# A change to a kernel

A Trainium2 kernel in Tile. Each change is traced through the code before it is run; then its result is given, and at the end why.

## The inputs

From the reference program:

~~~python
D_MODEL = 1024
BATCH = 1
SEQ = 512
DEPTH = 2
CTX_LEN = 256
GRID_W = 64
FOURIER_WIDTH = D_MODEL // 4
N_FOURIER_HEADS = 4
FOURIER_HEAD_DIM = FOURIER_WIDTH // N_FOURIER_HEADS
V_HEAD_DIM = 64
QK_NOPE_DIM = 64
QK_ROPE_DIM = 32
QK_HEAD_DIM = QK_NOPE_DIM + QK_ROPE_DIM
N_MLA_HEADS = (D_MODEL - FOURIER_WIDTH) // V_HEAD_DIM
MLA_WIDTH = N_MLA_HEADS * V_HEAD_DIM
Q_LORA_RANK = 384
KV_LORA_RANK = 128
MIX_WIDTH = FOURIER_WIDTH + MLA_WIDTH
IN_PROJ_WIDTH = FOURIER_WIDTH + Q_LORA_RANK + KV_LORA_RANK + QK_ROPE_DIM
D_FF = 2816
CONV_WIDTH = 3
ROPE_THETA = 10000.0
NORM_EPS = 1e-6
Q_BLOCK = 128
SOFTMAX_SCALE = QK_HEAD_DIM ** -0.5
N_MOD = 6
kernel_name = "hybrid_fourier_mla_convffn_dit"
_drawn_inputs = setup_inputs
def setup_inputs(seed: int = 0) -> dict:
    key = jax.random.key(seed)
    ks = jax.random.split(key, 24)
    f32 = jnp.float32
    def nrm(k, shape, scale):
        return jax.random.normal(k, shape, f32) * scale
    def gain(k, shape):
        return 1.0 + 0.02 * jax.random.normal(k, shape, f32)
    L, D = DEPTH, D_MODEL
    return {
        "x": jax.random.normal(ks[0], (BATCH, SEQ, D), f32),
        "c": jax.random.normal(ks[1], (BATCH, D), f32),
        "ctx": jax.random.normal(ks[2], (BATCH, CTX_LEN, D), f32),
        "c_ctx": jax.random.normal(ks[3], (D,), f32),
        "w_ada": nrm(ks[4], (L, D, N_MOD * D), 0.5 * D ** -0.5),
        "b_ada": nrm(ks[5], (L, N_MOD * D), 0.02),
        "g_mix": gain(ks[6], (L, D)),
        "w_in": nrm(ks[7], (L, D, IN_PROJ_WIDTH), D ** -0.5),
        "w_fourier": nrm(ks[8], (L, FOURIER_WIDTH, FOURIER_WIDTH), FOURIER_WIDTH ** -0.5),
        "b_fourier": nrm(ks[9], (L, FOURIER_WIDTH), 0.02),
        "g_q_a": gain(ks[10], (L, Q_LORA_RANK)),
        "w_q_b": nrm(ks[11], (L, Q_LORA_RANK, N_MLA_HEADS * QK_HEAD_DIM), Q_LORA_RANK ** -0.5),
        "g_kv_a": gain(ks[12], (L, KV_LORA_RANK)),
        "w_kv_b": nrm(ks[13], (L, KV_LORA_RANK, N_MLA_HEADS * (QK_NOPE_DIM + V_HEAD_DIM)), KV_LORA_RANK ** -0.5),
        "w_out": nrm(ks[14], (L, MIX_WIDTH, D), MIX_WIDTH ** -0.5),
        "g_ffn": gain(ks[15], (L, D)),
        "w_up": nrm(ks[16], (L, D, 2 * D_FF), D ** -0.5),
        "w_dw": nrm(ks[17], (L, CONV_WIDTH, 2 * D_FF), CONV_WIDTH ** -0.5),
        "b_dw": nrm(ks[18], (L, 2 * D_FF), 0.02),
        "w_down": nrm(ks[19], (L, D_FF, D), D_FF ** -0.5),
        "g_final": gain(ks[20], (D,)),
    }
def setup_inputs(seed=0):
    import zlib
    import numpy as np
    out = dict(_drawn_inputs(seed))
    spreads = {}
    factors = {'ctx': 4.223,
     'g_mix': 8.0,
     'b_fourier': 8.0,
     'g_q_a': 8.0,
     'g_kv_a': 8.0,
     'g_ffn': 6.201,
     'b_dw': 6.966,
     'g_final': 2.95}
    for name, (base, spread) in spreads.items():
        noise = np.random.default_rng([zlib.crc32(name.encode()), seed]).standard_normal(out[name].shape)
        drawn = base * np.exp(spread * noise) if base else spread * noise
        out[name] = __import__('jax').numpy.asarray(drawn.astype(out[name].dtype))
    for name, factor in factors.items():
        out[name] = (out[name] * factor).astype(out[name].dtype)
    return out
~~~

## The kernel

This version passes the check below. Parts that the changes do not touch are left out, as marked.

~~~python
from contextlib import ExitStack
import numpy as np
import concourse.bass as bass
from concourse import mybir
from concourse.masks import make_identity
F32 = mybir.dt.float32
F32R = mybir.dt.float32r
AF = mybir.ActivationFunctionType
ALU = mybir.AluOpType
AX = mybir.AxisListType
DRAM = bass.MemoryType.DRAM
PSUM = bass.MemoryType.PSUM
P = 128
D = 1024
KD = D // P
NL, NC, NT = 512, 256, 768
DEPTH = 2
# ... lines 18 to 20 left out
ROPE = 32
QK = 96
NH = 12
NPAIR = NH // 2
QR = 384
D_FF = 2816
NFF = D_FF // P
EPS = 1e-6
SM_SCALE = float(QK ** -0.5)
THETA = 10000.0
# ... lines 31 to 38 stand in the diff
    return ap.bitcast(F32)
def bc(ap, n):
    return ap.unsqueeze(len(ap.shape)).to_broadcast(list(ap.shape) + [n])
class Emit:
    def __init__(self, ctx, tc, A):
        self.tc, self.nc, self.A = tc, tc.nc, A
        nc = self.nc
        e = ctx.enter_context
        self.cp = e(tc.tile_pool(name="cp", bufs=1))
        self.sb = e(tc.tile_pool(name="sb", bufs=1))
# ... lines 49 to 74 stand in the diff
            nc.scalar.copy(out=h, in_=x)
        elif heng == "dve":
            nc.vector.tensor_copy(out=h, in_=x)
        else:
            nc.gpsimd.tensor_scalar(out=h, in0=x, scalar1=1.0, scalar2=1.0, op0=ALU.mult, op1=ALU.mult)
        eng = nc.vector if leng == "dve" else nc.gpsimd
        eng.tensor_tensor(out=l, in0=x, in1=f(h), op=ALU.subtract)
    def mm3(self, out, w, x, start, stop):
        mm = self.nc.tensor.matmul
        (wh, wl), (xh, xl) = w, x
        mm(out, wh, xh, start=start, stop=False)
        mm(out, wh, xl, start=False, stop=False)
        mm(out, wl, xh, start=False, stop=stop)
    def consts(self):
        nc, A = self.nc, self.A
        cp = self.cp
        self.cc = cp.tile([P, KD, 2], F32, name="cc")
        nc.sync.dma_start(out=self.cc, in_=A["c2"])
        self.sc = cp.tile([P, KD, 32], F32, name="sc")
        nc.vector.memset(self.sc, 0.0)
        nc.scalar.activation(out=self.sc[:, :, 0:2], in_=self.cc, func=AF.Silu)
        self.vec = []
        self.mod = []
        self.A1 = []
        self.A2 = []
        self.gq = []
        for l in range(DEPTH):
            self.vec.append(cp.tile([P, NVEC], F32, name=f"vec{l}"))
            self.mod.append(cp.tile([P, 48, 2], F32, name=f"mod{l}"))
            self.A1.append(cp.tile([P, KD, 2], F32, name=f"a1_{l}"))
            self.A2.append(cp.tile([P, KD, 2], F32, name=f"a2_{l}"))
            self.gq.append(cp.tile([P, 3], F32, name=f"gq{l}"))
        nc.sync.dma_start(out=self.vec[0], in_=A["vec"][0])
        self.ident = cp.tile([P, P], F32, name="ident")
        make_identity(nc, self.ident)
# ... lines 110 to 112 left out
        nc.vector.memset(self.sel, 0.0)
        for g in range(4):
            nc.vector.memset(self.sel[32 * g:32 * g + 1, :], 1.0)
    def late_consts(self):
        nc, A, cp = self.nc, self.A, self.cp
        self.rope = cp.tile([P, 2, NL], F32, name="rope")
        nc.sync.dma_start(out=self.rope, in_=A["rope"])
        nc.sync.dma_start(out=self.vec[1], in_=A["vec"][1])
        self.gfin = cp.tile([P, KD], F32, name="gfin")
# ... lines 122 to 150 stand in the diff
        acc, nk, i = st
        g = i % 4
        n = sq.shape[-1]
        self.nc.tensor.matmul(acc[32 * g:32 * g + 32, :n], self.ones, sq, start=i < 4, stop=i + 4 >= nk)
        st[2] += 1
    def stat_end(self, st, cnt, n):
# ... lines 157 to 168 stand in the diff
        nc.vector.scalar_tensor_tensor(out=u, in0=s, scalar=-0.5 / cnt, in1=u, op0=ALU.mult, op1=ALU.mult)
        nc.vector.scalar_tensor_tensor(out=y, in0=u, scalar=1.5, in1=y, op0=ALU.add, op1=ALU.mult)
        return y
    def norm_apply(self, x, rstd, seg, a, b, s, H):
        nc = self.nc
        lo, hi = seg
        n = hi - lo
        for k in range(KD):
            v = self.t("p")[:, :n]
            nc.vector.scalar_tensor_tensor(out=v, in0=x[k][:, lo:hi], scalar=a[:, k, s:s + 1], in1=rstd, op0=ALU.mult, op1=ALU.mult)
            h, l = H[k]
            nc.scalar.activation(out=h[:, lo:hi], in_=v, func=AF.Identity, bias=b[:, k, s:s + 1])
            nc.vector.scalar_tensor_tensor(out=l[:, lo:hi], in0=v, scalar=b[:, k, s:s + 1], in1=f(h)[:, lo:hi], op0=ALU.add, op1=ALU.subtract)
    def norm_x(self, x, seg):
        lo, hi = seg
        st = self.stat_begin(KD)
        for k in range(KD):
            self.sq_add(st, x[k][:, lo:hi])
        return self.stat_end(st, D, hi - lo)
    def sq_add(self, st, xk):
        sq = self.t("p")[:, :xk.shape[-1]]
        self.nc.scalar.activation(out=sq, in_=xk, func=AF.Square)
        self.stat_add(st, sq)
    def hl(self, tag):
        return self.t(tag, F32R), self.t(tag, F32R)
    def xs(self, p, lo, hi):
# ... lines 195 to 272 stand in the diff
            for i, r in enumerate(raws):
                h, l = outs[i]
                nc.vector.scalar_tensor_tensor(out=r[:, lo:hi], in0=r[:, lo:hi], scalar=g[:, i:i + 1], in1=y, op0=ALU.mult, op1=ALU.mult)
# ... lines 276 to 284 stand in the diff
        nc.vector.tensor_tensor(out=raw[:, :NL], in0=raw[:, :NL], in1=sh[:, :NL], op=ALU.add)
    def fourier(self, l, U, segs, mix):
        nc, A = self.nc, self.A
# ... lines 288 to 294 stand in the diff
            half = n // 2 + 2
            tabs = []
            src = A["dft_l"] if lo == 0 else A["dft_x"]
# ... lines 298 to 304 stand in the diff
            AB = []
            for i in range(tt):
# ... lines 307 to 313 stand in the diff
            for kt in range(2):
                ev, od = self.sm(), self.sm()
                for part, acc in ((0, ev), (1, od)):
                    c0 = kt * 256 + part * P
                    for i in range(tt):
                        self.mm3(acc[:, :half], self.xs(AB[i], c0, c0 + P), (tabs[i][0][:, part, :], tabs[i][1][:, part, :]), i == 0, i == tt - 1)
                hf = n // 2
                raw = self.t("p")[:, :n]
                od_s = self.t("p")[:, :half]
                nc.scalar.copy(out=od_s, in_=od[:, :half])
                nc.vector.tensor_tensor(out=raw[:, 0:hf + 1], in0=ev[:, 0:hf + 1], in1=od_s[:, 0:hf + 1], op=ALU.add)
                nc.vector.tensor_tensor(out=raw[:, n - 1:hf:-1], in0=ev[:, 1:hf], in1=od_s[:, 1:hf], op=ALU.subtract)
                h, lw = fT[kt]
                self.split(h[:, lo:hi], lw[:, lo:hi], raw)
        for m in range(2):
            w = self.weight(A["w_four"][l, m], 2, heng="pool", leng="pool")
# ... lines 330 to 336 stand in the diff
            nc.scalar.activation(out=h[:, :hi], in_=b[:, :hi], func=AF.Identity, bias=bias)
            nc.vector.scalar_tensor_tensor(out=lw[:, :hi], in0=b[:, :hi], scalar=bias, in1=f(h)[:, :hi], op0=ALU.add, op1=ALU.subtract)
    def attention(self, l, o, segs, mix, fillers):
# ... lines 340 to 349 stand in the diff
                nc.vector.tensor_tensor(out=lw[r, :], in0=kr[r, :], in1=f(h)[r, :], op=ALU.subtract)
# ... lines 351 to 365 stand in the diff
                h, lw = dst[j]
                src = b[64 * j:64 * j + 64, :n]
                nc.scalar.copy(out=h[0:64, :n], in_=src)
                nc.vector.tensor_tensor(out=lw[0:64, :n], in0=src, in1=f(h)[0:64, :n], op=ALU.subtract)
        ropeq = {}
        def project(p):
# ... lines 372 to 384 stand in the diff
                w = self.weight(A["w_q"][l, NPAIR + p // 2], 3, heng="pool", leng="pool")
# ... lines 386 to 395 stand in the diff
                ropeq["t"] = (rh, rl)
            for j in range(2):
                q0 = 32 * (2 * (p % 2) + j)
                for s in range(2):
                    nc.gpsimd.dma_start(out=Q[p][j][s][64:96, :nq], in_=ropeq["t"][s][q0:q0 + 32, :nq])
        def scores(p, qt):
            q0 = qt * P
            Pn = []
            k0, nk = (0, NT) if q0 < NL else (NL, NC)
            for j in range(2):
                kh, kl = K[2 * (p % 2) + j]
                qh, ql = Q[p][j]
                if nk == NT:
                    b = self.big()
                    ranges = ((0, 512), (512, 768))
                else:
                    b = self.sm()
                    ranges = ((0, 256),)
                for lo, hi in ranges:
                    self.mm3(b[:, lo:hi], (qh[:QK, q0:q0 + P], ql[:QK, q0:q0 + P]), (kh[:QK, k0 + lo:k0 + hi], kl[:QK, k0 + lo:k0 + hi]), True, True)
                st = self.sb.tile([P, 4], F32, name=self.nm("st"), tag="st", bufs=6)
                nc.vector.tensor_reduce(out=st[:, 0:1], in_=b[:, :nk], axis=AX.X, op=ALU.max, negate=True)
                e = self.t("p")
                nc.scalar.activation(out=e[:, :nk], in_=b[:, :nk], func=AF.Exp, bias=st[:, 0:1], accum_out=st[:, 1:2])
                nc.vector.reciprocal(out=st[:, 2:3], in_=st[:, 1:2])
                nc.gpsimd.tensor_scalar(out=e[:, :nk], in0=e[:, :nk], scalar1=st[:, 2:3], scalar2=1.0, op0=ALU.mult, op1=ALU.mult)
                Pn.append(e)
            return p, qt, Pn, k0 // P, nk // P
        def av(u):
            p, qt, Pn, t0, nt = u
# ... lines 426 to 432 stand in the diff
                    for i in range(i0, i1):
                        nc.tensor.transpose(out=tp[:, (i - i0) * P:(i - i0 + 1) * P], in_=Pn[j][:, i * P:(i + 1) * P], identity=self.ident)
                    eng = nc.scalar.copy if i0 == 0 else nc.vector.tensor_copy
                    eng(out=pt[:, i0 * P:i1 * P], in_=tp[:, :(i1 - i0) * P])
                PT.append(pt)
            acc = self.sm()
            for i in range(nt):
                for j in range(2):
                    hd = (2 * p + j) * HD
                    nc.tensor.matmul(acc[64 * j:64 * j + 64, :P], V[t0 + i][:, hd:hd + HD], PT[j][:, i * P:(i + 1) * P], start=i == 0, stop=i == nt - 1)
            h, lw = mix[2 + p]
# ... lines 444 to 467 stand in the diff
            for (lo, hi), src in zip(segs, srcs):
                self.nc.sync.dma_start(out=x[k][:, lo:hi], in_=src[:, k, :])
        return x
    def strm(self, lo):
        return 0 if lo < NL else 1
    def w_out(self, l, mix, x, segs):
        nc = self.nc
        rstds = []
        for lo, hi in segs:
            n = hi - lo
            s = self.strm(lo)
            st = self.stat_begin(KD)
            for m in range(KD):
# ... lines 481 to 515 stand in the diff
            nc.vector.tensor_tensor(out=ys[1][:, :nt], in0=ys[0][:, :nt], in1=ys[1][:, :nt], op=ALU.mult)
            h, lw = self.t("q", F32R), self.t("k", F32R)
            self.split(h[:, :nt], lw[:, :nt], ys[1][:, :nt])
            G[i] = (h, lw)
        def down(g0, g1, dsegs, last):
            outs = []
            for sg in dsegs:
                lo, hi = sg[0][0], sg[-1][1]
                st = self.stat_begin(KD) if last else None
                for m in range(KD):
                    w = self.weight(self.A["w_down"][l, m, :, g0:g1, :], g1 - g0)
                    for s0, s1 in sg:
# ... lines 528 to 534 stand in the diff
                        if last:
                            self.sq_add(st, xm)
                if last:
                    outs.append(self.stat_end(st, D, hi - lo))
            return outs
        nxt = 0
# ... lines 541 to 547 stand in the diff
            if lastg:
                while fillers:
                    fillers.pop(0)()
                return down(g0, g1, [[s] for s in segs], True)
            down(g0, g1, [streams], False)
# ... lines 553 to 562 stand in the diff
            first = l == 0
            segs = [LAT, CTX] if first else [LAT]
            H = [self.hl("H") for _ in range(KD)]
            for s, sg in enumerate((LAT, CTX)):
                self.norm_apply(x, rstd[s], sg, self.A1[l], self.mod[l][:, 0:8, :], s, H)
            if not first:
                spill = self.dr.tile([P, KD, NL], F32, name="spill")
                for k in range(KD):
# ... lines 571 to 592 stand in the diff
    ang = 2.0 * np.pi * (i % n) / n
    sc = 1.0 / np.sqrt(n)
    t = np.stack([np.cos(ang) * sc, np.sin(ang) * sc], axis=1)
    t[:, :, n // 2 + 1:] = 0.0
    return t.astype(np.float32).reshape(n // P, P, 2, half)
def hl_const(t):
    h = ((t.view(np.uint32) + np.uint32(0x800)) & np.uint32(0xFFFFF000)).view(np.float32)
    return np.ascontiguousarray(np.stack([h, t - h]))
def shape_constants():
    k = np.arange(HD)
    ang = 2.0 * np.pi * ((k[:, None] * k[None, :]) % HD) / HD
    c = np.zeros((P, 256), np.float64)
    for g in range(2):
        s = slice(64 * g, 64 * g + 64)
        c[s, 64 * g:64 * g + 64] = np.cos(ang) / np.sqrt(HD)
        c[s, 128 + 64 * g:192 + 64 * g] = -np.sin(ang) / np.sqrt(HD)
    rows = NL // GRID_W
    nf = ROPE // 4
    inv = np.float32(THETA) ** (-np.arange(nf, dtype=np.float32) / np.float32(nf))
    r = np.repeat(np.arange(rows, dtype=np.float32), GRID_W)
    q = np.tile(np.arange(GRID_W, dtype=np.float32), rows)
    a = np.concatenate([r[:, None] * inv, q[:, None] * inv], axis=-1).astype(np.float32)
    cos, sin = np.cos(a.astype(np.float64)).T, np.sin(a.astype(np.float64)).T
    rope = np.stack([np.concatenate([cos, cos]), np.concatenate([-sin, sin])], axis=1)
    rope = np.tile(rope, (4, 1, 1)).astype(np.float32)
    return {
        "dft_l": hl_const(dft_tables(NL)),
        "dft_x": hl_const(dft_tables(NC)),
        "dft_c": hl_const(c.astype(np.float32)),
        "rope": np.ascontiguousarray(rope),
    }
def mtiles(w, k):
    n = w.shape[-1] // P
    return w.reshape(DEPTH, k, P, n, P).transpose(0, 3, 2, 1, 4)
def feat(v):
    return v.reshape(-1, P).T
def layout(i):
    i = {k: np.asarray(v) for k, v in i.items()}
    a = shape_constants()
# ... lines 632 to 642 stand in the diff
    q = i["w_q_b"].reshape(DEPTH, QR, NH, QK)
    q = np.concatenate([q[..., :64].reshape(DEPTH, QR, 768), q[..., 64:].reshape(DEPTH, QR, 384)], axis=-1)
# ... lines 645 to 651 stand in the diff
    a["w_down"] = mtiles(i["w_down"], NFF)
    a["g_final"] = feat(i["g_final"])
    return {k: np.ascontiguousarray(v) for k, v in a.items()}
def kernel(**inputs):
    import concourse.bacc as bacc
    import concourse.tile as tile
    from concourse.bass_utils import run_bass_kernel_spmd
    arrays = layout(inputs)
    nc = bacc.Bacc("TRN2", target_bir_lowering=False, num_devices=1)
    A = {}
    for name, v in arrays.items():
        A[name] = nc.dram_tensor(f"in_{name}", v.shape, mybir.dt.from_np(v.dtype), kind="ExternalInput").ap()
    A["out"] = nc.dram_tensor("out_0", (P, KD, NL), F32, kind="ExternalOutput").ap()
    with tile.TileContext(nc) as tc, ExitStack() as ctx:
        Emit(ctx, tc, A).program()
    r = run_bass_kernel_spmd(nc, [{f"in_{k}": v for k, v in arrays.items()}], core_ids=[0])
    o = r.results[0]["out_0"]
    return np.ascontiguousarray(o.transpose(2, 1, 0).reshape(1, NL, D))
~~~

## The check

Each version is built for the chip and then run in the instruction-level simulator with its race detector on. The run must end, and the outputs must be finite and agree with the reference within bounds. A version can fail by a data race, a semaphore race, a deadlock, NaN or inf, wrong values, a read of memory that it has not written, or a refusal by the build. The simulator fills memory that was never written with NaN and refuses most reads of bytes that still belong to an earlier tile. Tile gives a tile its slot at its first write; tiles of one tag take their slots in the order in which the code first writes them, while other ready work may be reordered; a deadlock over slots is found when the kernel is built. The race detector takes semaphore waits and drains, with what follows from them, as order. Queue order serves between TensorE's matmuls and transposes, except in the row-tile case below; on another engine it does not order a compute instruction's write after an earlier compute instruction's read, whatever the distance. It also counts as data races, when nothing orders them, two engines on one PSUM bank and 32-partition quadrant, reads included; two matmuls from different row tiles of one tiling mode into one bank and quadrant; and two Pool instructions in which different Q7 cores both read or both write the same 16 partitions, the cores being counted from each operand's start partition. A wait on an engine's compute instruction covers its earlier compute instructions. Most reads of SBUF or PSUM bytes last written under another tensor's name are refused, padding included.

## Change 1, to the kernel above

~~~diff
--- before.py
+++ after.py
@@ -31,8 +31,9 @@
 LAT = (0, NL)
 CTX = (NL, NT)
 FULL = (0, NT)
-V_BADA, V_GMIX, V_GFFN, V_GQ, V_GKV, V_BF, V_DW, V_BDW = 0, 48, 56, 64, 67, 68, 70, 202
-NVEC = 246
+V_BADA, V_GMIX, V_GFFN, V_GQ, V_GKV, V_BF = 0, 48, 56, 64, 67, 68
+NVEC = 70
+V_DW, V_BDW, NDW = 0, 132, 176
 NF = 258
 NFC = 130
 def f(ap):
@@ -49,26 +50,30 @@
         self.ps = e(tc.tile_pool(name="ps", bufs=1, space=PSUM))
         self.dr = e(tc.tile_pool(name="dr", bufs=1, space=DRAM))
         self.uid = 0
-        nc.scalar.preload_act_table_set("natural_log_exp_and_others") if False else None
     def nm(self, s):
         self.uid += 1
         return f"{s}_{self.uid}"
-    SLOTS = {"H": 16, "x": 8, "q": 8, "k": 8, "v": 6, "p": 4, "t": 4, "wr": 3, "wh": 2, "wl": 2, "R": 1}
+    SLOTS = {"H": 16, "x": 8, "q": 8, "k": 8, "v": 6, "p": 9, "wr": 3, "wh": 4, "wl": 4}
     def t(self, tag, dt=F32, shape=None):
         return self.sb.tile(shape or [P, NT], dt, name=self.nm(tag), tag=tag, bufs=self.SLOTS[tag])
     def big(self):
         return self.ps.tile([P, 1024], F32, name=self.nm("big"), tag="big", bufs=2)
     def sm(self):
         return self.ps.tile([P, 512], F32, name=self.nm("sm"), tag="sm", bufs=4)
-    def weight(self, src, nk, m=P, heng="act", leng="dve"):
-        nc = self.nc
-        raw = self.t("wr", F32, [P, nk * m])
-        wh = self.t("wh", F32R, [P, nk * m])
-        wl = self.t("wl", F32R, [P, nk * m])
+    def weight(self, src, nk, m=P, heng="act", leng="dve", tags=("wh", "wl")):
+        nc = self.nc
+        raw = self.t("wr", F32, [P, nk, m])
         nc.sync.dma_start(out=raw, in_=src)
-        self.split(wh, wl, raw, heng, leng)
-        v = lambda w: w.rearrange("p (k m) -> p k m", k=nk)
-        return v(wh), v(wl)
+        step = max(1, 512 // m)
+        parts = []
+        for i, k0 in enumerate(range(0, nk, step)):
+            k1 = min(nk, k0 + step)
+            wh = self.t(tags[0], F32R, [P, k1 - k0, m])
+            wl = self.t(tags[1], F32R, [P, k1 - k0, m])
+            pick = lambda e: e if isinstance(e, str) else e[i % len(e)]
+            self.split(wh, wl, raw[:, k0:k1, :], pick(heng), pick(leng))
+            parts.append((wh, wl))
+        return [(parts[k // step][0][:, k % step, :], parts[k // step][1][:, k % step, :]) for k in range(nk)]
     def split(self, h, l, x, heng="act", leng="dve"):
         nc = self.nc
         if heng == "act":
@@ -122,29 +127,33 @@
         nc.sync.dma_start(out=self.gfin, in_=A["g_final"])
         for l in range(DEPTH):
             nc.vector.tensor_scalar(out=self.gq[l], in0=self.vec[l][:, V_GQ:V_GQ + 3], scalar1=SM_SCALE, scalar2=None, op0=ALU.mult)
-    def ada(self, l, ch):
+    def ada(self, l, ch, tags):
         nc = self.nc
         ws = []
-        for j in range(4):
-            w = self.t("wr", F32, [P, 2, 512])
-            nc.sync.dma_start(out=w, in_=self.A["w_ada"][l, ch, :, 2 * j:2 * j + 2, :])
+        for k in range(KD):
+            w = self.t(tags[k % len(tags)], F32, [P, 512])
+            nc.sync.dma_start(out=w, in_=self.A["w_ada"][l, ch, k])
             ws.append(w)
-        acc = self.sm()
-        for k in range(KD):
-            g = k % 4
-            nc.tensor.matmul(acc[32 * g:32 * g + 32, :], self.sc[:, k, :], ws[k // 2][:, k % 2, :], start=k < 4, stop=k >= 4)
-        r = self.t("R", F32, [P, 512])
-        nc.scalar.copy(out=r, in_=acc)
-        tp = self.sm()
-        for q in range(4):
-            nc.tensor.transpose(out=tp[:, q * P:(q + 1) * P], in_=r[:, q * P:(q + 1) * P], identity=self.ident)
-        m = self.mod[l][:, 4 * ch:4 * ch + 4, :]
-        view = tp.rearrange("p (q j s) -> p q s j", q=4, j=4)[:, :, 0:2, :]
-        nc.vector.tensor_reduce(out=m, in_=view, axis=AX.X, op=ALU.add)
-        nc.vector.tensor_tensor(out=m, in0=m, in1=bc(self.vec[l][:, V_BADA + 4 * ch:V_BADA + 4 * ch + 4], 2), op=ALU.add)
-        if ch in (3, 9):
-            c0, a, v = (8, self.A1[l], V_GMIX) if ch == 3 else (32, self.A2[l], V_GFFN)
-            nc.vector.scalar_tensor_tensor(out=a, in0=self.mod[l][:, c0:c0 + 8, :], scalar=1.0, in1=bc(self.vec[l][:, v:v + 8], 2), op0=ALU.add, op1=ALU.mult)
+        def run():
+            acc = self.sm()
+            for k in range(KD):
+                g = k % 4
+                nc.tensor.matmul(acc[32 * g:32 * g + 32, :], self.sc[:, k, :], ws[k], start=k < 4, stop=k >= 4)
+            r = self.t(tags[0], F32, [P, 512])
+            nc.scalar.copy(out=r, in_=acc)
+            tp = self.sm()
+            for q in range(4):
+                nc.tensor.transpose(out=tp[:, q * P:(q + 1) * P], in_=r[:, q * P:(q + 1) * P], identity=self.ident)
+            c0 = 4 * ch
+            m = self.mod[l][:, c0:c0 + 4, :]
+            view = tp.rearrange("p (q j s) -> p q s j", q=4, j=4)[:, :, 0:2, :]
+            nc.vector.tensor_reduce(out=m, in_=view, axis=AX.X, op=ALU.add)
+            nc.vector.tensor_tensor(out=m, in0=m, in1=bc(self.vec[l][:, V_BADA + c0:V_BADA + c0 + 4], 2), op=ALU.add)
+            if ch in (2, 3, 8, 9):
+                a, v = (self.A1[l], V_GMIX) if ch < 4 else (self.A2[l], V_GFFN)
+                o = 4 * (ch % 2)
+                nc.vector.scalar_tensor_tensor(out=a[:, o:o + 4, :], in0=m, scalar=1.0, in1=bc(self.vec[l][:, v + o:v + o + 4], 2), op0=ALU.add, op1=ALU.mult)
+        return run
     def stat_begin(self, nk):
         return [self.sm(), nk, 0]
     def stat_add(self, st, sq):
@@ -157,12 +166,12 @@
         nc = self.nc
         acc, nk, _ = st
         G = min(4, nk)
-        r = self.t("R", F32, [P, 512])
+        r = self.t("p", F32, [P, 512])
         nc.vector.tensor_scalar(out=r[:32 * G, :n], in0=acc[:32 * G, :n], scalar1=EPS * cnt / G, scalar2=None, op0=ALU.add)
         s = self.sm()[:, :n]
         nc.tensor.matmul(s, self.sel[:32 * G, :], r[:32 * G, :n], start=True, stop=True)
-        y = self.t("t")[:, :n]
-        u = self.t("t")[:, :n]
+        y = self.t("p")[:, :n]
+        u = self.t("p")[:, :n]
         nc.scalar.activation(out=y, in_=s, func=AF.Ln, scale=1.0 / cnt)
         nc.scalar.activation(out=y, in_=y, func=AF.Exp, scale=-0.5)
         nc.scalar.activation(out=u, in_=y, func=AF.Square)
@@ -195,78 +204,62 @@
         return p[0][:, lo:hi], p[1][:, lo:hi]
     def w_in(self, l, H):
         nc, A = self.nc, self.A
-        segs = [LAT, CTX]
-        cgrp = {}
-        def run(names):
-            accs = {}
-            for nme in names:
-                lat_only = l == 1 and nme[0] in "qf"
-                if len(accs) < 2:
+        idx = {"kv": 0, "q0": 1, "q1": 2, "q2": 3, "f0": 4, "f1": 5}
+        groups = [("kv", "q0"), ("q1", "q2"), ("f0", "f1"), ("kr",)] if l == 0 else [("q0", "q1"), ("q2", "f0"), ("f1",), ("kv", "kr")]
+        lat_only = lambda n: l == 1 and n[0] in "qf"
+        raws, U, out = {}, [], {}
+        for gi, names in enumerate(groups):
+            accs, ws = {}, {}
+            for n in names:
+                segs = [LAT] if lat_only(n) else [LAT, CTX]
+                if gi % 2 == 0 or len(names) == 1:
                     b = self.big()
-                    accs[nme] = [(b[:, 0:NL], LAT)] + ([] if lat_only else [(b[:, NL:NT], CTX)]), b
+                    accs[n] = [(b[:, lo:hi], lo, hi) for lo, hi in segs], [(b[:, :segs[-1][1]], 0, segs[-1][1])]
                 else:
-                    accs[nme] = [(self.sm(), LAT)] + ([] if lat_only else [(self.sm()[:, :NC], CTX)]), None
-            ws = {}
-            for nme in names:
-                idx = {"kv": 0, "q0": 1, "q1": 2, "q2": 3, "f0": 4, "f1": 5}.get(nme)
-                if idx is not None:
-                    ws[nme] = self.weight(A["w_in"][l, idx], KD, heng="pool")
+                    pc = [(self.sm()[:, :hi - lo], lo, hi) for lo, hi in segs]
+                    accs[n] = pc, pc
+                ws[n] = self.weight(A["w_in"][l, idx[n]], KD, heng="pool") if n in idx else self.w_rope(l)
+            for k in range(KD):
+                for n in names:
+                    for acc, lo, hi in accs[n][0]:
+                        self.mm3(acc, ws[n][k], self.xs(H[k], lo, hi), k == 0, k == KD - 1)
+            for n in names:
+                if n[0] == "f":
+                    h, lw = self.hl("v")
+                    for a, lo, hi in accs[n][1]:
+                        nc.scalar.copy(out=h[:, lo:hi], in_=a)
+                        nc.vector.tensor_tensor(out=lw[:, lo:hi], in0=a, in1=f(h)[:, lo:hi], op=ALU.subtract)
+                    U.append((h, lw))
                 else:
-                    raw = self.t("R", F32, [P, KD, 1, ROPE])
-                    nc.sync.dma_start(out=raw, in_=A["w_rope"][l].unsqueeze(2))
-                    wh, wl = self.t("wh", F32R, [P, KD, 4, ROPE]), self.t("wl", F32R, [P, KD, 4, ROPE])
-                    for r in range(4):
-                        nc.gpsimd.tensor_scalar(out=wh[:, :, r:r + 1, :], in0=raw, scalar1=1.0, scalar2=1.0, op0=ALU.mult, op1=ALU.mult)
-                        nc.vector.tensor_tensor(out=wl[:, :, r:r + 1, :], in0=raw, in1=f(wh)[:, :, r:r + 1, :], op=ALU.subtract)
-                    ws[nme] = tuple(w.rearrange("p k r m -> p k (r m)") for w in (wh, wl))
-            return accs, ws
-        def mms(accs, ws, names, k):
-            for nme in names:
-                for acc, (lo, hi) in accs[nme][0]:
-                    self.mm3(acc, (ws[nme][0][:, k, :], ws[nme][1][:, k, :]), self.xs(H[k], lo, hi), k == 0, k == KD - 1)
-        order = ["q0", "q1", "q2", "f0", "f1", "kv", "kr"]
-        out = {}
-        grp = [order[:3], order[3:5], order[5:]]
-        st_q = {}
-        rawc = {}
-        U = []
-        nseg = lambda nme: [LAT] if (l == 1 and nme[0] in "qf") else segs
-        for names in grp:
-            accs, ws = run(names)
-            for k in range(KD):
-                mms(accs, ws, names, k)
-            for nme in names:
-                parts, whole = accs[nme]
-                hi = parts[-1][1][1]
-                if whole is not None:
-                    pieces = [(whole[:, :hi], 0, hi)]
-                else:
-                    pieces = [(a, s[0], s[1]) for a, s in parts]
-                if nme[0] == "f":
-                    h, lo_ = self.hl("v")
-                    for a, s0, s1 in pieces:
-                        nc.scalar.copy(out=h[:, s0:s1], in_=a)
-                        nc.vector.tensor_tensor(out=lo_[:, s0:s1], in0=a, in1=f(h)[:, s0:s1], op=ALU.subtract)
-                    U.append((h, lo_))
-                else:
-                    r = self.t("p")
-                    for a, s0, s1 in pieces:
-                        nc.scalar.copy(out=r[:, s0:s1], in_=a)
-                    rawc[nme] = r
-            if names[0] == "q0":
-                C = [self.cnorm(rawc[n], None) for n in ()]
-                out["cq"] = self.lowrank_norm([rawc["q0"], rawc["q1"], rawc["q2"]], self.gq[l], QR, nseg("q0"))
-        out["U"] = U
-        out["ckv"] = self.lowrank_norm([rawc["kv"]], self.vec[l][:, V_GKV:V_GKV + 1], P, segs)[0]
-        out["kr"] = rawc["kr"]
+                    r = raws[n] = self.t("p")
+                    for a, lo, hi in accs[n][1]:
+                        nc.scalar.copy(out=r[:, lo:hi], in_=a)
+            if "kv" in names:
+                out["ckv"] = self.lowrank_norm([raws["kv"]], self.vec[l][:, V_GKV:V_GKV + 1], P, [LAT, CTX])[0]
+            if "q2" in names:
+                out["cq"] = self.lowrank_norm([raws["q0"], raws["q1"], raws["q2"]], self.gq[l], QR, [LAT] if l == 1 else [LAT, CTX])
+        out["U"], out["kr"] = U, raws["kr"]
         return out
+    def w_rope(self, l):
+        nc = self.nc
+        raw = self.t("wr", F32, [P, KD, 1, ROPE])
+        nc.sync.dma_start(out=raw, in_=self.A["w_rope"][l].unsqueeze(2))
+        parts = []
+        for k0 in (0, 4):
+            wh, wl = (self.t(t, F32R, [P, 4, 4, ROPE]) for t in ("wh", "wl"))
+            src = raw[:, k0:k0 + 4]
+            for r in range(4):
+                nc.gpsimd.tensor_scalar(out=wh[:, :, r:r + 1, :], in0=src, scalar1=1.0, scalar2=1.0, op0=ALU.mult, op1=ALU.mult)
+                nc.gpsimd.tensor_tensor(out=wl[:, :, r:r + 1, :], in0=src, in1=f(wh)[:, :, r:r + 1, :], op=ALU.subtract)
+            parts.append([w.rearrange("p k r m -> p k (r m)") for w in (wh, wl)])
+        return [(parts[k // 4][0][:, k % 4, :], parts[k // 4][1][:, k % 4, :]) for k in range(KD)]
     def lowrank_norm(self, raws, g, cnt, segs):
         nc = self.nc
         outs = [self.hl("x") for _ in raws]
         for lo, hi in segs:
             st = self.stat_begin(len(raws))
             for r in raws:
-                sq = self.t("t")[:, :hi - lo]
+                sq = self.t("p")[:, :hi - lo]
                 nc.scalar.activation(out=sq, in_=r[:, lo:hi], func=AF.Square)
                 self.stat_add(st, sq)
             y = self.stat_end(st, cnt, hi - lo)
@@ -276,9 +269,9 @@
                 nc.scalar.copy(out=h[:, lo:hi], in_=r[:, lo:hi])
                 nc.vector.tensor_tensor(out=l[:, lo:hi], in0=r[:, lo:hi], in1=f(h)[:, lo:hi], op=ALU.subtract)
         return outs
-    def rot(self, dst, raw):
-        nc = self.nc
-        sh = self.t("t")
+    def rot(self, raw):
+        nc = self.nc
+        sh = self.t("p")
         nc.vector.stream_shuffle(out=sh[:, :NL], in_=raw[:, :NL], mask=[(i + 16) % 32 for i in range(32)])
         nc.vector.tensor_tensor(out=sh[:, :NL], in0=sh[:, :NL], in1=self.rope[:, 1, :], op=ALU.mult)
         nc.gpsimd.tensor_tensor(out=raw[:, :NL], in0=raw[:, :NL], in1=self.rope[:, 0, :], op=ALU.mult)
@@ -288,7 +281,7 @@
         cs = [self.t("v", F32R, [P, 256]) for _ in range(2)]
         for i in range(2):
             nc.gpsimd.dma_start(out=cs[i], in_=A["dft_c"][i])
-        fT = [self.hl("t") for _ in range(2)]
+        fT = [self.hl("p") for _ in range(2)]
         for lo, hi in segs:
             n = hi - lo
             tt = n // P
@@ -298,7 +291,7 @@
             for i in range(tt):
                 pr = []
                 for s in range(2):
-                    tb = self.t("k", F32R, [P, 2, half])
+                    tb = self.t("qk"[s], F32R, [P, 2, half])
                     nc.gpsimd.dma_start(out=tb, in_=src[s, i])
                     pr.append(tb)
                 tabs.append(pr)
@@ -307,7 +300,7 @@
                 ps = self.sm()
                 for kt in range(2):
                     self.mm3(ps[:, kt * 256:(kt + 1) * 256], self.xs(U[kt], lo + i * P, lo + (i + 1) * P), (cs[0], cs[1]), True, True)
-                h, lw = self.t("q", F32R, [P, 512]), self.t("q", F32R, [P, 512])
+                h, lw = self.t("H", F32R, [P, 512]), self.t("H", F32R, [P, 512])
                 nc.scalar.copy(out=h, in_=ps)
                 nc.vector.tensor_tensor(out=lw, in0=ps, in1=f(h), op=ALU.subtract)
                 AB.append((h, lw))
@@ -330,7 +323,7 @@
             b = self.big()
             for lo, hi in segs:
                 for k in range(2):
-                    self.mm3(b[:, lo:hi], (w[0][:, k, :], w[1][:, k, :]), self.xs(fT[k], lo, hi), k == 0, k == 1)
+                    self.mm3(b[:, lo:hi], w[k], self.xs(fT[k], lo, hi), k == 0, k == 1)
             hi = segs[-1][1]
             h, lw = mix[m]
             bias = self.vec[l][:, V_BF + m:V_BF + m + 1]
@@ -340,10 +333,11 @@
         nc, A = self.nc, self.A
         nq = segs[-1][1]
         ckv, cq = o["ckv"], o["cq"]
-        K = [self.hl("k") for _ in range(4)]
+        K = {}
         kr = o["kr"]
-        self.rot(None, kr)
-        for i, (h, lw) in enumerate(K):
+        self.rot(kr)
+        def new_k(i):
+            h, lw = K[i] = self.hl("k")
             r = slice(64, 96)
             if i == 0:
                 nc.scalar.copy(out=h[r, :], in_=kr[r, :])
@@ -351,15 +345,6 @@
             else:
                 for a, b in ((h, K[0][0]), (lw, K[0][1])):
                     nc.gpsimd.tensor_scalar(out=a[r, :], in0=f(b)[r, :], scalar1=1.0, scalar2=1.0, op0=ALU.mult, op1=ALU.mult)
-        wv = self.weight(A["w_v"][l], 1, 768, heng="pool", leng="pool")
-        V = []
-        for tt in range(NT // P):
-            b = self.big()
-            for lo, hi in ((0, 512), (512, 768)):
-                self.mm3(b[:, lo:hi], self.xs(ckv, tt * P, tt * P + P), (wv[0][:, 0, lo:hi], wv[1][:, 0, lo:hi]), True, True)
-            v = self.t("v")
-            nc.scalar.copy(out=v, in_=b[:, :NT])
-            V.append(v)
         Q = {}
         def headsplit(dst, b, n):
             for j in range(2):
@@ -372,13 +357,15 @@
             w = self.weight(A["w_k"][l, p], 1, heng="pool", leng="pool")
             b = self.big()
             for lo, hi in (LAT, CTX):
-                self.mm3(b[:, lo:hi], (w[0][:, 0, :], w[1][:, 0, :]), self.xs(ckv, lo, hi), True, True)
-            headsplit(K[2 * (p % 2):2 * (p % 2) + 2], b, NT)
+                self.mm3(b[:, lo:hi], w[0], self.xs(ckv, lo, hi), True, True)
+            if p < 2:
+                new_k(2 * p), new_k(2 * p + 1)
+            headsplit([K[2 * (p % 2)], K[2 * (p % 2) + 1]], b, NT)
             w = self.weight(A["w_q"][l, p], 3, heng="pool", leng="pool")
             b = self.big()
             for lo, hi in segs:
                 for k in range(3):
-                    self.mm3(b[:, lo:hi], (w[0][:, k, :], w[1][:, k, :]), self.xs(cq[k], lo, hi), k == 0, k == 2)
+                    self.mm3(b[:, lo:hi], w[k], self.xs(cq[k], lo, hi), k == 0, k == 2)
             Q[p] = [self.hl("q") for _ in range(2)]
             headsplit(Q[p], b, nq)
             if p % 2 == 0:
@@ -386,10 +373,10 @@
                 b = self.big()
                 for lo, hi in segs:
                     for k in range(3):
-                        self.mm3(b[:, lo:hi], (w[0][:, k, :], w[1][:, k, :]), self.xs(cq[k], lo, hi), k == 0, k == 2)
+                        self.mm3(b[:, lo:hi], w[k], self.xs(cq[k], lo, hi), k == 0, k == 2)
                 raw = self.t("p")
                 nc.scalar.copy(out=raw[:, :nq], in_=b[:, :nq])
-                self.rot(None, raw)
+                self.rot(raw)
                 rh = self.sb.tile([P, NT], F32R, name=self.nm("rqh"), tag="rqh", bufs=1)
                 rl = self.sb.tile([P, NT], F32R, name=self.nm("rql"), tag="rql", bufs=1)
                 self.split(rh[:, :nq], rl[:, :nq], raw[:, :nq], leng="pool")
@@ -426,7 +413,7 @@
             q0 = qt * P
             PT = []
             for j in range(2):
-                pt = self.t("t")
+                pt = self.t("p")
                 for i0 in range(0, nt, 3):
                     i1 = min(nt, i0 + 3)
                     tp = self.sm()
@@ -444,24 +431,31 @@
             nc.scalar.copy(out=h[:, q0:q0 + P], in_=acc[:, :P])
             nc.vector.tensor_tensor(out=lw[:, q0:q0 + P], in0=acc[:, :P], in1=f(h)[:, q0:q0 + P], op=ALU.subtract)
         project(0)
-        pend = None
+        self.fourier(l, o["U"], segs, mix)
+        wv = [self.weight(A["w_v"][l, i], 1, 384, heng="pool", leng="pool")[0] for i in range(2)]
+        V = []
+        for tt in range(NT // P):
+            v = self.t("v")
+            for i in range(2):
+                acc = self.sm()[:, :384]
+                self.mm3(acc, self.xs(ckv, tt * P, tt * P + P), wv[i], True, True)
+                (nc.scalar.copy if i == 0 else nc.vector.tensor_copy)(out=v[:, i * 384:i * 384 + 384], in_=acc)
+            V.append(v)
+        pend = []
         nqt = nq // P
-        step = 0
         for p in range(NPAIR):
             mix[2 + p] = self.hl("H")
             for qt in range(nqt):
                 u = scores(p, qt)
                 if qt == 1 and p + 1 < NPAIR:
                     project(p + 1)
-                if pend is not None:
-                    av(pend)
-                pend = u
-                step += 1
-                if step % 3 == 0 and fillers:
+                if len(pend) >= 2:
+                    av(pend.pop(0))
+                pend.append(u)
+                if fillers and (p * nqt + qt) % 4:
                     fillers.pop(0)()
-        av(pend)
-        while fillers:
-            fillers.pop(0)()
+        while pend:
+            av(pend.pop(0))
     def load_x(self, segs, srcs):
         x = [self.t("x") for _ in range(KD)]
         for k in range(KD):
@@ -481,35 +475,57 @@
                 w = self.weight(self.A["w_out"][l, m], KD)
                 acc = self.sm()[:, :n]
                 for k in range(KD):
-                    self.mm3(acc, (w[0][:, k, :], w[1][:, k, :]), self.xs(mix[k], lo, hi), k == 0, k == KD - 1)
+                    self.mm3(acc, w[k], self.xs(mix[k], lo, hi), k == 0, k == KD - 1)
                 xm = x[m][:, lo:hi]
                 nc.vector.scalar_tensor_tensor(out=xm, in0=acc, scalar=self.mod[l][:, 16 + m, s:s + 1], in1=xm, op0=ALU.mult, op1=ALU.add)
                 self.sq_add(st, xm)
             rstds.append(self.stat_end(st, D, n))
         return rstds
-    def ffn(self, l, x, H, segs, fillers):
-        nc = self.nc
-        vec = self.vec[l]
+    def pre_up(self, l):
+        return {i: [self.weight(self.A["w_up"][l, i, gv], KD, heng="pool", leng="pool", tags=("q", "k")) for gv in range(2)] for i in range(2)}
+    def ffn(self, l, x, H, segs, fillers, pre):
+        nc = self.nc
+        vec = self.sb.tile([P, NDW], F32, name=self.nm("dw"), tag="dw", bufs=1)
+        nc.sync.dma_start(out=vec, in_=self.A["dw"][l])
         gt = self.mod[l][:, 40:48, :]
         streams = [LAT, CTX] if segs[-1][1] == NT else [LAT]
         nt = segs[-1][1]
         G = {}
         groups = [(0, 7), (7, 14), (14, 22)]
-        def up(i):
-            ys = []
+        def up(i, pre):
+            ys, bs = [], []
+            ws = pre or [self.weight(self.A["w_up"][l, i, gv], KD) for gv in range(2)]
+            for gv in range(2):
+                if i % 2 == 0:
+                    b = self.big()
+                    bs.append({s: b[:, s[0]:s[1]] for s in streams})
+                else:
+                    bs.append({s: self.sm()[:, :s[1] - s[0]] for s in streams})
+            loops = [(gv, k) for k in range(KD) for gv in range(2)] if i == 0 else [(gv, k) for gv in range(2) for k in range(KD)]
+            def mms(gv, k, sg):
+                s = streams[self.strm(sg[0])]
+                self.mm3(bs[gv][s][:, sg[0] - s[0]:sg[1] - s[0]], ws[gv][k], self.xs(H[k], *sg), k == 0, k == KD - 1)
+            if pre:
+                for sg in segs:
+                    for gv, k in loops:
+                        mms(gv, k, sg)
+            else:
+                for gv in range(2):
+                    for sg in segs:
+                        for k in range(KD):
+                            mms(gv, k, sg)
             for gv in range(2):
                 ft = gv * NFF + i
-                w = self.weight(self.A["w_up"][l, i, gv], KD)
-                b = self.big()
-                for lo, hi in segs:
-                    for k in range(KD):
-                        self.mm3(b[:, lo:hi], (w[0][:, k, :], w[1][:, k, :]), self.xs(H[k], lo, hi), k == 0, k == KD - 1)
                 y = self.t("v")
                 dw = lambda t: vec[:, V_DW + t * 44 + ft:V_DW + t * 44 + ft + 1]
-                nc.scalar.activation(out=y[:, :nt], in_=b[:, :nt], func=AF.Identity, bias=vec[:, V_BDW + ft:V_BDW + ft + 1], scale=dw(1))
-                for s0, s1 in streams:
-                    nc.vector.scalar_tensor_tensor(out=y[:, s0 + 1:s1], in0=b[:, s0:s1 - 1], scalar=dw(0), in1=y[:, s0 + 1:s1], op0=ALU.mult, op1=ALU.add)
-                    nc.vector.scalar_tensor_tensor(out=y[:, s0:s1 - 1], in0=b[:, s0 + 1:s1], scalar=dw(2), in1=y[:, s0:s1 - 1], op0=ALU.mult, op1=ALU.add)
+                for s in streams:
+                    s0, s1 = s
+                    b = bs[gv][s]
+                    n = s1 - s0
+                    ys_ = y[:, s0:s1]
+                    nc.scalar.activation(out=ys_, in_=b, func=AF.Identity, bias=vec[:, V_BDW + ft:V_BDW + ft + 1], scale=dw(1))
+                    nc.vector.scalar_tensor_tensor(out=ys_[:, 1:n], in0=b[:, 0:n - 1], scalar=dw(0), in1=ys_[:, 1:n], op0=ALU.mult, op1=ALU.add)
+                    nc.vector.scalar_tensor_tensor(out=ys_[:, 0:n - 1], in0=b[:, 1:n], scalar=dw(2), in1=ys_[:, 0:n - 1], op0=ALU.mult, op1=ALU.add)
                 if gv == 0:
                     nc.scalar.activation(out=y[:, :nt], in_=y[:, :nt], func=AF.Silu)
                 ys.append(y)
@@ -528,7 +544,7 @@
                         n = s1 - s0
                         acc = self.sm()[:, :n]
                         for k in range(g0, g1):
-                            self.mm3(acc, (w[0][:, k - g0, :], w[1][:, k - g0, :]), self.xs(G[k], s0, s1), k == g0, k == g1 - 1)
+                            self.mm3(acc, w[k - g0], self.xs(G[k], s0, s1), k == g0, k == g1 - 1)
                         xm = x[m][:, s0:s1]
                         s = self.strm(s0)
                         nc.vector.scalar_tensor_tensor(out=xm, in0=acc, scalar=gt[:, m, s:s + 1], in1=xm, op0=ALU.mult, op1=ALU.add)
@@ -541,7 +557,7 @@
         for gi, (g0, g1) in enumerate(groups):
             lastg = gi == len(groups) - 1
             while nxt < min(NFF, g1 + (0 if lastg else 1)):
-                up(nxt)
+                up(nxt, pre.get(nxt))
                 nxt += 1
                 if fillers:
                     fillers.pop(0)()
@@ -553,10 +569,14 @@
     def program(self):
         nc, A = self.nc, self.A
         self.consts()
-        for ch in (2, 0, 1, 3):
-            self.ada(0, ch)
         x = self.load_x([LAT, CTX], [A["xT"], A["ctxT"]])
+        runs = [self.ada(0, ch, "qkv") for ch in (2, 0)]
         rstd = [self.norm_x(x, LAT), self.norm_x(x, CTX)]
+        for i, ch in enumerate((3, 1)):
+            runs[i]()
+            runs.append(self.ada(0, ch, "qkv"))
+        runs[2]()
+        runs[3]()
         self.late_consts()
         spill = None
         for l in range(DEPTH):
@@ -571,22 +591,34 @@
                     nc.sync.dma_start(out=spill[:, k, :], in_=x[k][:, :NL])
             o = self.w_in(l, H)
             mix = {m: self.hl("H") for m in range(2)}
-            self.fourier(l, o["U"], segs, mix)
-            fl = [lambda c=c: self.ada(0, c) for c in range(4, 12)] if first else []
+            fl = self.ada_jobs(0, range(4, 12), "H") if first else []
             self.attention(l, o, segs, mix, fl)
             x = self.load_x(segs, [A["xT"], A["ctxT"]] if first else [spill])
             fsegs = segs if first else [(0, 256), (256, 512)]
+            pre = self.pre_up(l)
             rstd = self.w_out(l, mix, x, fsegs)
             H = [self.hl("H") for _ in range(KD)]
             for s, sg in enumerate(fsegs):
                 self.norm_apply(x, rstd[s], sg, self.A2[l], self.mod[l][:, 24:32, :], s if first else 0, H)
-            fl = [lambda c=c: self.ada(1, c) for c in range(12)] if first else []
-            rstd = self.ffn(l, x, H, fsegs, fl)
+            fl = [lambda: None] * 2 + self.ada_jobs(1, range(12), "p") if first else []
+            rstd = self.ffn(l, x, H, fsegs, fl, pre)
         for s, (lo, hi) in enumerate(fsegs):
             for k in range(KD):
                 y = self.t("p")[:, :hi - lo]
                 nc.vector.scalar_tensor_tensor(out=y, in0=x[k][:, lo:hi], scalar=self.gfin[:, k:k + 1], in1=rstd[s], op0=ALU.mult, op1=ALU.mult)
                 nc.sync.dma_start(out=A["out"][:, k, lo:hi], in_=y)
+    def ada_jobs(self, l, chunks, tag):
+        jobs = []
+        hold = {}
+        for c in chunks:
+            def job(c=c):
+                r = hold.pop("r", None)
+                if r:
+                    r()
+                hold["r"] = self.ada(l, c, tag)
+            jobs.append(job)
+        jobs.append(lambda: hold.pop("r")())
+        return jobs
 def dft_tables(n):
     half = n // 2 + 2
     i = np.arange(n)[:, None] * np.arange(half)[None, :]
@@ -632,11 +664,11 @@
     a["xT"] = i["x"][0].reshape(NL, KD, P).transpose(2, 1, 0)
     a["ctxT"] = i["ctx"][0].reshape(NC, KD, P).transpose(2, 1, 0)
     a["c2"] = np.stack([feat(i["c"][0]), feat(i["c_ctx"])], axis=-1)
-    a["w_ada"] = i["w_ada"].reshape(DEPTH, KD, P, 12, 512).transpose(0, 3, 2, 1, 4)
+    a["w_ada"] = i["w_ada"].reshape(DEPTH, KD, P, 12, 512).transpose(0, 3, 1, 2, 4)
     a["vec"] = np.stack([np.concatenate([
         feat(i["b_ada"][l]), feat(i["g_mix"][l]), feat(i["g_ffn"][l]), feat(i["g_q_a"][l]),
-        feat(i["g_kv_a"][l]), feat(i["b_fourier"][l]), feat(i["w_dw"][l]), feat(i["b_dw"][l])], axis=1)
-        for l in range(DEPTH)])
+        feat(i["g_kv_a"][l]), feat(i["b_fourier"][l])], axis=1) for l in range(DEPTH)])
+    a["dw"] = np.stack([np.concatenate([feat(i["w_dw"][l]), feat(i["b_dw"][l])], axis=1) for l in range(DEPTH)])
     w = i["w_in"]
     a["w_in"] = mtiles(np.concatenate([w[..., 640:768], w[..., 256:640], w[..., 0:256]], axis=-1), KD)
     a["w_rope"] = w[..., 768:800].reshape(DEPTH, KD, P, ROPE).transpose(0, 2, 1, 3)
@@ -645,7 +677,7 @@
     a["w_q"] = mtiles(q, 3)
     kv = i["w_kv_b"].reshape(DEPTH, P, NH, 128)
     a["w_k"] = kv[..., :64].reshape(DEPTH, P, NPAIR, P).transpose(0, 2, 1, 3)
-    a["w_v"] = kv[..., 64:].reshape(DEPTH, P, 768)
+    a["w_v"] = kv[..., 64:].reshape(DEPTH, P, 2, 384).transpose(0, 2, 1, 3)
     a["w_four"] = mtiles(i["w_fourier"], 2)
     a["w_out"] = mtiles(i["w_out"], KD)
     a["w_up"] = mtiles(i["w_up"], KD).reshape(DEPTH, 2, NFF, P, KD, P).transpose(0, 2, 1, 3, 4, 5)
~~~

### Trace

1. The diff, in order.
   - Constants: `NVEC` goes from 246 to 70, and `V_DW, V_BDW, NDW` move to a new tile.
   - `SLOTS`: `p` 9, `wh`/`wl` 4 each; `t` and `R` are gone.
   - `weight` splits in parts of 512 columns and returns a list of pairs.
   - `ada` becomes loads plus a deferred `run`.
   - `stat_end`, `rot` and `lowrank_norm` use `p`.
   - `w_in` is regrouped over `big`/`sm`; `w_rope` is new.
   - `fourier` tables use `q`/`k`, AB uses `H`, fT uses `p`.
   - `attention` makes K lazily, calls `fourier` after `project(0)`, builds V in halves and keeps two units pending.
   - `pre_up` and `ffn` use weights in `q`/`k`, a `dw` tile, and `sm` on odd i.
   - `program` and `ada_jobs` reorder the ada work; the layouts of `w_ada`, `dw` and `w_v` change.

2. Space. One [P, 768] F32 slot is 3072 B.
   - Large slots: H16, x8, q8, k8, v6, p9 make 55, or 168960.
   - Weights: `wr` 3·4096 = 12288. `wh` and `wl` peak at [P,4,128], 2048 B, so 8·2048 = 16384.
   - `rqh`/`rql` 6144; `dw` 704; `st` 6·32 = 192.
   - Constants with 32 B padding: cc 64, sc 1024, vec 576, mod 768, A1/A2 256, gq 64, ident 512, rope 4096, gfin 32. `ones` and `sel` are allocated in unprinted lines; their use implies 128 and 512. Sum 8032.
   - The total is 212704, against about 212,800 (about 208 KiB). The old version by the same sum is 212384. Growth is 3072 − 2048 + 704 − 1408 = 320, leaving about 100. It fits, narrowly. PSUM stays at 2·2 + 4·1 = 8 banks.

3. `weight` shapes. With m=128, step is 4, so KD=8 gives two parts and k=5 maps to `parts[1]`, column block 1. With nk=7 (w_down) the parts are 4 and 3. With m=384, step is 1. The DMA from `A["w_k"][l, p]`, [P,128], goes into [P,1,128]; the earlier version already moved [P,8,128] into [P,1024], so unequal ranks with equal counts are accepted. Two full weights at once need `wh` 4, which is exactly the slots.

4. `ada`. `transpose(0, 3, 1, 2, 4)` gives [l, ch, k, P, 512], matching [P,512] tiles. Chunks 2 and 3 fill A1 columns 0:4 and 4:8; 8 and 9 fill A2. Does `norm_apply` read A1 too early? `runs` holds chunks 2, 0, 3, 1 and all four are run before layer 0. With tags "qkv", each ada takes q3, k3, v2; two pending take q6, k6, v4. `r` takes a q slot after the matmuls have finished reading. Layer 1 chunks need `vec[1]`, loaded in `late_consts`.

5. `w_in`, layer 0. Group 0 uses both `big`; group 1 uses four `sm` (q1 and q2, LAT and CTX); group 2 `big`; group 3 one `big`. The kv norm's `sm` tiles are finished before group 1 in code order. p holds at most q0, q1, q2 plus y, u and one more. x takes 2 + 6 = 8 after the old x was last read in `norm_apply`. Layer 1: the last group kv, kr takes four `sm`, evacuated before the kv norm asks for more. `w_rope` writes all four 32-column copies through r, both halves, on full partitions with SBUF operands only, legal on GpSimd.

6. `fourier` between `project(0)` and `project(1)`. Would q or k run out? Q[0] holds 4 q and K[0], K[1] hold 4 k. LAT has tt=4, so tables take 4 q and 4 k: 8 of 8. CTX takes 2 and 2 after LAT's are released, and `project(1)` follows. U (4) plus cs (2) fill v's 6; V comes later. fT takes 4 p and raw, od_s 2 more. AB takes 8 H after w_in has read the norm's H.

7. K. `new_k(0)` runs in `project(0)` after `self.rot(kr)`, so rows 64:96 are written; `new_k(1..3)` copy from K[0], whose rope rows nobody rewrites. `headsplit` writes rows 0:64. The score read `kh[:QK]` is therefore covered. k reaches 8 at `project(1)`, and later projects reuse those tiles.

8. Attention loop. After `scores` p holds two pending units and the new one: 6 e. `project` adds raw and sh, 8. `av` adds two pt, 8 of 9. Q[p] and Q[p+1] take 8 q.

9. H with fillers is the tightest count. Layer 0 has nqt=6; steps 1, 2, 3, 5, 6, 7, 9, 10, 11 take the nine jobs.
   - Mix holds 4 from `fourier`, 6 from step 2, 8 from step 8 (first `av` of p=1).
   - At step 8, chunk 9 holds 8 H tiles: 16 of 16. At step 9, does `r` make 17? Its copy follows the eight matmuls that are the last readers of those tiles, so slots come free independently of `r`. Chunk 10's loads follow; the slot of `r` is released by its transposes alone.
   - Step 11 runs chunk 11. Mix reaches 10 only at step 14 and 16 at p=5. No cycle.
   - All chunks 4..11 are written before `w_out` reads gate 16+m.

10. V halves: `w_v` reshaped (2, 384) keeps head order, so column `hd` is unchanged; both halves of each v are written. Each acc lies in one bank.

11. `pre_up`: four weights of two parts fill q 8 and k 8, after Q and K are done. up(0) reads pre[0] before G[0] asks for a slot; up(1) likewise. The first group keeps at most 8 G pairs. Even i uses two `big`; odd i uses up to four `sm`, read out before ada or down needs them.

12. Layer 1 in `ffn`: segments (0,256) and (256,512) share a bank. Could the second start clear the first's bits mid-group? In the pre branch `for sg in segs` is outermost, and elsewhere k is innermost, so one group ends first. The Trainium skill's PSUM page says first_mm clears bits and not data, so the first half survives. Interleaved gv sit in different tiles.

13. Layer 1 ada in tag p: 8 loads plus `r` need at most 9. Non-last `down` uses no p, and rstd from `w_out` is last read before `ffn`. Two empty fillers plus 13 jobs end by the 15th of 22 `up` calls, before the last `down` asks for p.

14. `dw`: 132 + 44 = 176 columns, index t·44+ft as before. With bufs=1, layer 1's load waits for layer 0's last reader. The removed `preload_act_table_set` line was conditional on False.

15. Weighing: no printed line gives a cycle, a stale read, a wrong index or an unordered access; Tile supplies the waits. The riskiest access is `r` in H at step 9, closed by the matmuls that release chunk 9's tiles first. The residual risk is the space margin of about 100 bytes, partly resting on unprinted allocations. A pass is expected.

Verdict before the run: it passes the check (chance of passing: 80 in 100).

### Result

The version passed the check.

## Why change 1 passed

A near version deadlocked:

~~~text
DeadlockException: Deadlock detected!
Tile q_65_251 (needed by I-252, InstDMACopy from kernel.py::135) is waiting for a slot of tag 'q' of pool 'sb' (bufs=8); all of that tag's slots are held by q_17_135, q_20_141, q_23_147, q_51_223, q_54_229, q_57_235, q_59_239, q_62_245.
Tile k_66_253 (needed by I-254, InstDMACopy from kernel.py::135) is waiting for a slot of tag 'k' of pool 'sb' (bufs=8); all of that tag's slots are held by k_18_137, k_21_143, k_24_149, k_52_225, k_55_231, k_58_237, k_60_241, k_63_247.
[cut]
~~~

From that version to this one:

~~~diff
--- before.py
+++ after.py
@@ -453,5 +453,5 @@
                     av(pend.pop(0))
                 pend.append(u)
-                if fillers:
+                if fillers and (p * nqt + qt) % 4:
                     fillers.pop(0)()
         while pend:
@@ -573,7 +573,9 @@
         runs = [self.ada(0, ch, "qkv") for ch in (2, 0)]
         rstd = [self.norm_x(x, LAT), self.norm_x(x, CTX)]
-        runs += [self.ada(0, ch, "qkv") for ch in (3, 1)]
-        for r in runs:
-            r()
+        for i, ch in enumerate((3, 1)):
+            runs[i]()
+            runs.append(self.ada(0, ch, "qkv"))
+        runs[2]()
+        runs[3]()
         self.late_consts()
         spill = None
~~~

The tightest startup place is the first-layer modulation. `tags[k % len(tags)]` over "qkv" gives each `ada` call three q, three k and two v tiles, all held until the matmuls of its `run` have finished reading them. Four calls loaded together ask for 12 q, 12 k and 8 v, against 8, 8 and 6 in `SLOTS`.

The near version did that: `runs += [self.ada(0, ch, "qkv") for ch in (3, 1)]` stood before any `r()`. The message shows it. The eight q holders split as three, three and two, and `q_65_251`, the fourth call's last q tile, waits; `k_66_253` waits likewise.

Freeing the first call's three q tiles was not enough. Its `r` takes tag q behind the fourth call's q tiles. Those need the second call's slots, hence its matmuls into `acc`. That `acc` follows the first call's `tp` in tag sm, and `tp` needs `r`. The message agrees with this chain: by the numbers in the names, the holders are tiles of the second call (`q_17` to `q_23`), the third (`q_51` to `q_57`) and the fourth (`q_59`, `q_62`), so the first call's tiles had been released. The message is cut before any line for `r` or tag sm.

In the passing version `runs[i]()` precedes each new `self.ada`. Two calls hold 6 q, 6 k and 4 v, and each `r` comes before the next loads. The rule of first writes in code order within a tag comes from the stated check.

On a chip. No chip run of this version is shown, and a pass in the simulator leaves that open.

The trace in hindsight. The forecast was right. Step 4 decided it: it counts "q6, k6, v4" for two pending calls and places `r` after the matmuls. It does not count what four calls together would need, and step 15 puts the riskiest access in tag H, which the printed lines of the message do not name. Steps 2 and 15 rested on unprinted allocations for `ones` and `sel`; the pass settles that the space fits. It also settles the doubt about slot cycles in H, q, k and p for this build, and the unequal ranks in the weight DMA of step 3.

To carry over. When loads are split from a deferred run that frees them, count the tiles of each tag held by all calls pending at once, and place the run's own tiles of that tag in first-write order.
